# A change to a kernel

A Trainium2 kernel in Tile for eight cores. Each change is traced through the code before it is run; then its result is given, and at the end why.

## The inputs

From the reference program:

~~~python
D_MODEL = 1024
BATCH = 1
SEQ = 512
DEPTH = 2
GRID_W = 64
CTX_LEN = 256
EPS = 1e-6
N_MOD = 6
ATTN_HEADS = 8
ATTN_KV_HEADS = 2
HEAD_DIM = 64
AXIS_DIM = HEAD_DIM // 2
ROPE_THETA = 10000.0
Q_BLOCK = 128
SSM_HEADS = 8
SSM_HEAD_DIM = 64
SSM_D_INNER = SSM_HEADS * SSM_HEAD_DIM
SSM_GROUPS = 2
SSM_STATE = 64
SSM_CONV_W = 3
SSM_CHUNK = 128
SSM_CONV_DIM = SSM_D_INNER + 2 * SSM_GROUPS * SSM_STATE
Q_DIM = ATTN_HEADS * HEAD_DIM
KV_DIM = ATTN_KV_HEADS * HEAD_DIM
IDX_K = Q_DIM
IDX_V = IDX_K + KV_DIM
IDX_Z = IDX_V + KV_DIM
IDX_XBC = IDX_Z + SSM_D_INNER
IDX_DT = IDX_XBC + SSM_CONV_DIM
IN_PROJ_DIM = IDX_DT + 2 * SSM_HEADS
MIX_OUT_DIM = Q_DIM + SSM_D_INNER
SC_CONV_W = 3
FFN_HIDDEN = -(-(8 * D_MODEL) // (3 * 256)) * 256
N_EVEN = (DEPTH + 1) // 2
N_ODD = DEPTH // 2
kernel_name = "hybrid_gqa_ssd_shortconv_dit_block"
~~~

The reference program's inputs, by name, type and shape, before any split over the cores:

~~~text
x: bfloat16 [1, 512, 1024]
c: bfloat16 [1, 1024]
ctx: bfloat16 [1, 256, 1024]
c_ctx: bfloat16 [1024]
ada_w: bfloat16 [2, 1024, 6144]
ada_b: bfloat16 [2, 6144]
norm_mix: bfloat16 [2, 1024]
norm_ffn: bfloat16 [2, 1024]
ffn_w_gate: bfloat16 [2, 1024, 2816]
ffn_w_up: bfloat16 [2, 1024, 2816]
ffn_w_down: bfloat16 [2, 2816, 1024]
hy_w_in: bfloat16 [1, 1024, 2064]
hy_q_norm: bfloat16 [1, 64]
hy_k_norm: bfloat16 [1, 64]
hy_conv_w: bfloat16 [1, 3, 768]
hy_conv_b: bfloat16 [1, 768]
hy_dt_bias: bfloat16 [1, 2, 8]
hy_a_log: bfloat16 [1, 2, 8]
hy_d_skip: bfloat16 [1, 8]
hy_ssm_norm: bfloat16 [1, 512]
hy_w_out: bfloat16 [1, 1024, 1024]
sc_w_in: bfloat16 [1, 1024, 3072]
sc_conv_w: bfloat16 [1, 3, 1024]
sc_w_out: bfloat16 [1, 1024, 1024]
final_norm: bfloat16 [1024]
~~~

## The kernel

This version passes the check below. Parts that the changes do not touch are left out, as marked.

~~~python
# ... lines 1 to 3 stand in the diff
BF = mybir.dt.bfloat16
F32 = mybir.dt.float32
# ... lines 6 to 12 stand in the diff
SHARE = {
    "YOA": "wo", "YOB": "sco", "H2A": "Hl", "wgu1": "wa2", "wd1": "wa1", "scw": "W", "H3A": "H1A", "H3B": "H1B",
    "part0A": "pT", "slots0A": "wa0", "part0B": "rope", "slots0B": "sel",
    "part1A": "pT", "slots1A": "wa0", "part1B": "rope", "slots1B": "sel",
    "sgA": "rq", "sgB": "vds", "gbs": "qc1", "usA": "qg", "usB": "WG", "yoA": "qc2", "yoB": "rs", "MB": "tmp0",
    "hidA": "qsq", "hidB": "bxT", "x3A": "x0A", "x3B": "x0B",
}
def input_shard_spec():
    return {
# ... lines 22 to 32 left out
def rope_tables():
    t = np.arange(512)
    row, col = (t // 64).astype(np.float32), (t % 64).astype(np.float32)
    inv = (1.0 / (10000.0 ** (np.arange(0, 32, 2, dtype=np.float32) / np.float32(32)))).astype(np.float32)
    ang = np.concatenate([row[:, None] * inv, col[:, None] * inv], -1).astype(np.float32)
# ... lines 38 to 54 left out
def small_constants():
# ... lines 56 to 64 left out
    return np.concatenate([np.eye(128, dtype=np.float32), blk, rot] + masks, 1)
class InOrder:
    def __init__(self, tc, engine):
        self.tc, self.engine, self.strict = tc, engine, True
    def __getattr__(self, name):
        method = getattr(self.engine, name)
        def call(*args, **kwargs):
            ins = method(*args, **kwargs)
            return self.tc.keep_in_program_order(ins) if self.strict else ins
        return call
def kernel(tc, ins, outs):
    nc = tc.nc
    P = nc.gpsimd
    PE, V, S = InOrder(tc, nc.tensor), InOrder(tc, nc.vector), InOrder(tc, nc.scalar)
    PE.strict = False
    out = outs[0]
    np_bf = mybir.dt.np(BF)
    cst_d = nc.inline_tensor(np.ascontiguousarray(constants()), name="cst_table")
    sel_d = nc.inline_tensor(np.ascontiguousarray(row_selectors().astype(np_bf)), name="sel_table")
    rope_d = nc.inline_tensor(np.ascontiguousarray(rope_tables()), name="rope_table")
    csb_d = nc.inline_tensor(np.ascontiguousarray(small_constants().astype(np_bf)), name="csb_table")
# ... lines 86 to 94 stand in the diff
            return psa.tile([128, 512], F32, name="bank")
        def bankb():
            return psa.tile([128, 1024], BF, name="bank")
        def bank2():
            return psb.tile([128, 1024], F32, name="bank2")
        def table(name):
            S.preload_act_table_set(name)
        def warm(ps, n):
            for _ in range(n):
                tc.keep_in_program_order(PE.matmul(ps, onesb[:], warmb[:], start=True, stop=True))
        LOGEXP, SILU = "natural_log_exp_and_others", "silu_and_others"
        dma, dma2 = InOrder(tc, nc.sync).dma_start, S.dma_start
        def after(load, ins):
            tc.add_manual_dep(
                load.ins,
                ins.ins.name,
                mybir.DependencyInfo(mybir.DependencyClass.Sync, mybir.DependencyReason.DATA),
                reason="bulk load behind an exchange",
            )
        def gather(pieces, kind="repeat"):
            outs_ = [p[1] for p in pieces]
            with tc.collective(replica_groups=G8, shared_outs=outs_, sems=len(pieces)) as cc:
                for (make, o, i, pat), sem in zip(pieces, cc.sems):
                    if make is not None:
                        make()
                    inc = cc.remote_dma_broadcast_einops(o, i, remote_sem=sem, **{kind: pat})
                    cc.wait_inc(sem, inc, acquire=[o])
                return cc.last_trigger
        table(LOGEXP)
        wa0 = T([128, 2048], BF, "wa0")
        dma(out=wa0[:], in_=ins["ada_w"][0, :, 0:2048])
        cc2 = T([128, 2], BF, "cc2")
        dma2(out=cc2[:, 0:1], in_=ins["c"].rearrange("a p -> p a"))
        dma2(out=cc2[:, 1:2], in_=ins["c_ctx"].rearrange("(p a) -> p a", a=1))
# ... lines 129 to 131 left out
        dma(out=xr[64:96], in_=ins["ctx"][0])
        pid = nc.sync.partition_id()
        grp = pid // 4
        dma(out=xr[0:64], in_=ins["x"][0, bass.ds(pid * 64, 64), :])
        vec1 = T([128, 128], BF, "vec1")
        dma2(out=vec1[0:96], in_=ins["ada_b"].rearrange("l (r p) -> (l r) p", p=128))
        dma2(out=vec1[96:112], in_=ins["norm_mix"].rearrange("l (r p) -> (l r) p", p=128))
        dma2(out=vec1[112:128], in_=ins["norm_ffn"].rearrange("l (r p) -> (l r) p", p=128))
        wv = ins["hy_w_in"][0].rearrange("(k p) n -> p k n", p=128)
# ... lines 141 to 159 stand in the diff
        P.dma_start(out=vec2[32:40, 64:128], in_=ins["hy_ssm_norm"][0].rearrange("(r p) -> r p", p=64))
        bs = T([128, 8], BF, "bs")
        P.dma_start(out=bs[:, 0:2], in_=ins["hy_dt_bias"][0].rearrange("a b -> (a b)").partition_broadcast(128))
# ... lines 163 to 175 stand in the diff
        onesf = T([128, 128], F32, "onesf")
        V.memset(onesf[:], 1.0)
        warmb = T([128, 512], BF, "warmb")
        V.memset(warmb[:], 1.0)
        epst = T([128, 1], F32, "epst")
        V.memset(epst[:], EPS)
        def rsqrt(dst, src, n):
            S.activation(dst, src, AF.Ln, bias=epst[0 : dst.shape[0]], scale=1.0 / n)
            S.activation(dst, dst, AF.Exp, scale=-0.5)
        ce = T([128, 2], F32, "ce")
        S.activation(ce[:], cc2[:], AF.Exp, scale=-1.0)
        V.tensor_scalar_add(ce[:], ce[:], 1.0)
        V.reciprocal(ce[:], ce[:])
        cs = T([128, 2], BF, "cs")
        V.tensor_tensor(cs[:], cc2[:], ce[:], OP.mult)
        pa = bank()
        for j in range(16):
            PE.matmul(pa[:, 2 * j : 2 * j + 2], wa0[:, j * 128 : j * 128 + 128], cs[:], start=True, stop=True)
# ... lines 194 to 197 left out
        S.activation(junk[:], xr[:], AF.Square, accum_out=ssx[:])
        rsx = T([96, 1], F32, "rsx")
        rsqrt(rsx[:], ssx[:], 1024)
        dfull = T([96, 96], F32, "dfull")
        V.tensor_scalar(dfull[:], eyeb[0:96, 0:96], rsx[:], None, OP.mult)
# ... lines 203 to 206 left out
        after(w_first, gather([(None, MA[:], ma[:], "R p f -> S p R f")]))
        xn = bank2()
# ... lines 209 to 213 left out
        tp = bankb()
        PE.transpose(tp[:, 0:128], vec1[:], eyeb)
        V.tensor_copy(vT[:], tp[:, 0:128])
# ... lines 217 to 222 left out
        V.tensor_reduce(mo[:].rearrange("p m k w -> p (m k w)"), MA[:].rearrange("p r f -> p f r"), AX.X, OP.add)
        S1 = T([128, 8, 2], F32, "S1")
        B1 = T([128, 8, 2], F32, "B1")
        V.tensor_tensor(S1[:], mo[:, 1], b1[:].unsqueeze(2).to_broadcast([128, 8, 2]), OP.add)
        V.tensor_tensor(S1[:], S1[:], nmix[:, 0, :].unsqueeze(2).to_broadcast([128, 8, 2]), OP.mult)
        V.tensor_tensor(B1[:], mo[:, 0], adab[:, 0, 0, :].unsqueeze(2).to_broadcast([128, 8, 2]), OP.add)
# ... lines 229 to 232 left out
        def h0(k0, k1, w):
            a, b, Hd = ((0, 64, Hl), (64, 96, Hc))[w]
            def f():
                n = [128, k1 - k0, b - a]
                V.tensor_tensor(tmp0[:, k0:k1, a:b], xnv[:, k0:k1, a:b], S1[:, k0:k1, w : w + 1].to_broadcast(n), OP.mult)
                V.tensor_tensor(ho[:, k0:k1, a:b], tmp0[:, k0:k1, a:b], B1[:, k0:k1, w : w + 1].to_broadcast(n), OP.add)
            return f, Hd[:, k0:k1], ho[:, k0:k1, a:b], "R p k f -> S p k R f"
        trig0 = gather([h0(0, 2, 0), h0(0, 4, 1), h0(2, 4, 0), h0(4, 6, 0), h0(4, 8, 1), h0(6, 8, 0)])
        rope = T([128, 1024], F32, "rope")
        after(dma(out=rope[:], in_=rope_d[:]), trig0)
        cstt = T([128, 256], F32, "cstt")
        dma(out=cstt[:], in_=cst_d[:])
        sel = T([48, 15, 128], BF, "sel")
        dma(out=sel[:].rearrange("p r n -> p (r n)"), in_=sel_d[:])
        wa1 = T([128, 4096], BF, "wa1")
        wa2 = T([128, 6144], BF, "wa2")
        for j in range(2):
            dma(out=wa1[:, j * 2048 : j * 2048 + 2048], in_=ins["ada_w"][0, :, 2048 + j * 2048 : 4096 + j * 2048])
        for j in range(3):
            dma(out=wa2[:, j * 2048 : j * 2048 + 2048], in_=ins["ada_w"][1, :, j * 2048 : j * 2048 + 2048])
        wo = T([128, 8, 1024], BF, "wo")
        wgu, wd = [], []
        def load_up(l):
            wgu.append(T([128, 2, 8, 352], BF, f"wgu{l}"))
            first = dma(out=wgu[l][:, 0], in_=ins["ffn_w_gate"][l].rearrange("(k p) n -> p k n", p=128))
            dma(out=wgu[l][:, 1], in_=ins["ffn_w_up"][l].rearrange("(k p) n -> p k n", p=128))
            return first
        def load_down(l):
            wd.append(T([128, 3, 1024], BF, f"wd{l}"))
            first = dma(out=wd[l][:, 0:2, :], in_=ins["ffn_w_down"][l, 0:256].rearrange("(k p) n -> p k n", p=128))
            dma(out=wd[l][0:96, 2, :], in_=ins["ffn_w_down"][l, 256:352])
            return first
        dma(out=wo[0:64], in_=ins["hy_w_out"][0, 0:512].rearrange("(r p) n -> p r n", p=64))
        dma(out=wo[64:128], in_=ins["hy_w_out"][0, 512:1024].rearrange("(r p) n -> p r n", p=64))
        upf, lof = cstt[:, 0:128], cstt[:, 128:256]
        rcos, rsin = rope[:, 0:512], rope[:, 512:1024]
        xps = bank()
        xpv = xps[:].rearrange("p (k h t) -> p k h t", k=8, h=2)
        for k in range(8):
            PE.matmul(xps[:, k * 64 : k * 64 + 64], xr[0:64, k * 128 : k * 128 + 128], eyeb[0:64, 0:64], start=True, stop=True)
# ... lines 273 to 302 stand in the diff
        gu = T([128, 514], BF, "gu")
        for t, n in ((pl, 514), (pc, 258), (pz, 514), (gu, 514)):
            P.memset(t[:, 0:1], 0.0)
            P.memset(t[:, n - 1 : n], 0.0)
        qT = T([65, 512], BF, "qT")
        kT = T([65, 768], BF, "kT")
        P.memset(kT[64:65, :], 1.0)
        vb = T([128, 6, 128], BF, "vb")
        P.memset(vb[:, :, 64:128], 1.0)
        PE.strict = True
        qkp, vtp, bxl, czp = bank(), bank(), bank(), bank()
        nq, cx = bank2(), bank2()
        qkc, bxc = cx[:, 0:256], cx[:, 512:768]
        vtv = vtp[:, 0:396].rearrange("p (t n) -> p t n", t=6)
        lat = lambda k: Hl[:, k].rearrange("p r f -> p (r f)")
        ctx_ = lambda k: Hc[:, k].rearrange("p r f -> p (r f)")
        def in_qk(k):
            PE.matmul(qkp[:], W[:, k, 0:128], lat(k), start=(k == 0), stop=(k == 7))
            PE.matmul(qkc, W[:, k, 0:128], ctx_(k), start=(k == 0), stop=(k == 7))
        def in_v(k):
            for i in range(6):
                tok = lat(k)[:, i * 128 : i * 128 + 128] if i < 4 else ctx_(k)[:, (i - 4) * 128 : (i - 3) * 128]
                PE.matmul(vtv[:, i, :], tok, W[:, k, 128:194], start=(k == 0 and i == 0), stop=(k == 7), skip_group_check=True)
        def in_bx(k):
            PE.matmul(bxl[:], W[:, k, 194:322], lat(k), start=(k == 0), stop=(k == 7))
            PE.matmul(bxc, W[:, k, 194:322], ctx_(k), start=(k == 0), stop=(k == 7))
        def in_cz(k):
            PE.matmul(czp[:], W[:, k, 322:450], lat(k), start=(k == 0), stop=(k == 7))
        warm(qkp[:], NWARM)
        for k in range(2):
            in_qk(k)
            in_v(k)
            in_bx(k)
# ... lines 336 to 341 stand in the diff
        S.activation(qsq[:, 0:512], qkp[:], AF.Square)
        S.activation(qsq[:, 512:768], qkc, AF.Square)
        gq = v2[:, 19:20]
        qg = T([128, 768], BF, "qg")
        V.tensor_scalar(qg[:, 0:512], qkp[:], gq, None, OP.mult)
        V.tensor_scalar(qg[64:128, 512:768], qkc[64:128], gq[64:128], None, OP.mult)
        qc1 = T([128, 512], F32, "qc1")
        P.tensor_tensor(qc1[:], qg[:, 0:512], rcos, OP.mult)
        PE.matmul(nq[:, 0:512], blk, qsq[:, 0:512], start=True, stop=True)
        PE.matmul(nq[:, 512:768], blk, qsq[:, 512:768], start=True, stop=True)
        rot = bank()
        PE.matmul(rot[:], rotm, qg[:, 0:512], start=True, stop=True)
        dtr = T([128, 6, 2], F32, "dtr")
        V.tensor_tensor(dtr[:], vtv[:, :, 64:66], bs[:, 0:2].unsqueeze(1).to_broadcast([128, 6, 2]), OP.add)
        dta = T([128, 6, 2], F32, "dta")
        V.scalar_tensor_tensor(dta[:], dtr[:], -1.0, dtr[:], OP.mult, OP.max)
        V.tensor_copy(vb[:, :, 0:64], vtv[:, :, 0:64])
        rq = T([128, 768], F32, "rq")
        rsqrt(rq[:], nq[:, 0:768], 64)
        S.activation(dta[:], dta[:], AF.Exp, scale=-1.0)
        S.activation(dta[:], dta[:], AF.Ln, bias=onesf[:, 0:1])
        qc2 = T([128, 512], F32, "qc2")
        V.tensor_tensor(qc2[:], rot[:], rsin, OP.mult)
        V.tensor_tensor(qc2[:], qc2[:], qc1[:], OP.add)
        V.tensor_tensor(kT[0:64, 0:512], qc2[64:128], rq[64:128, 0:512], OP.mult)
        P.tensor_tensor(kT[0:64, 512:768], qg[64:128, 512:768], rq[64:128, 512:768], OP.mult)
        V.tensor_tensor(qT[0:64, :], qc2[0:64], rq[0:64, 0:512], OP.mult)
        nm = T([128, 4], F32, "nm")
        def rowmax(i):
            sp_ = bank2()
# ... lines 372 to 376 left out
        S.copy(pz[:, 1:513], czp[:])
# ... lines 378 to 381 left out
        da = T([128, 6, 2], F32, "da")
        V.scalar_tensor_tensor(dt[:], dtr[:], 0.0, dta[:], OP.max, OP.add)
        V.tensor_scalar(lnd[:], dt[:], 1e-18, None, OP.max)
        S.activation(lnd[:], lnd[:], AF.Ln)
        table(SILU)
        V.scalar_tensor_tensor(da[:], dt[:], -1.0, na[:].unsqueeze(1).to_broadcast([128, 6, 2]), OP.mult, OP.mult)
        rowmax(0)
        for k in range(6, 8):
            in_bx(k)
        zs = T([128, 512], F32, "zs")
        S.activation(zs[64:128], pz[64:128, 1:513], AF.Silu)
        S.copy(pl[:, 1:513], bxl[:])
        S.copy(pc[:, 1:257], bxc)
# ... lines 395 to 411 stand in the diff
        pk = T([128, 16], F32, "pk")
        V.tensor_copy(pk[:, 0:8].rearrange("p (d t) -> p d t", d=2), acol[:, 0:2, 0:4])
        V.tensor_scalar(pk[:, 8:16].rearrange("p (d t) -> p d t", d=2), adj[:, :, 0:4], -1.0, None, OP.mult)
        p48 = T([128, 3, 16], BF, "p48")
        for j in range(2):
            V.tensor_copy(p48[:, j, :], pk[:])
# ... lines 418 to 438 stand in the diff
        S.activation(xbl[:], yl[:], AF.Silu, bias=v2[:, 11:12])
        S.activation(xbc[:], yc, AF.Silu, bias=v2[:, 11:12])
# ... lines 441 to 450 stand in the diff
            PE.matmul(D[:], sel[:, d, :], rA[:].rearrange("p c n -> p (c n)"), start=False, stop=False)
# ... lines 452 to 457 stand in the diff
        decay(1, nbb)
        R = bank()
        PE.matmul(R[:], sel[:, 2, :], rA[:].rearrange("p c n -> p (c n)"), start=True, stop=True)
        ER = T([128, 512], BF, "ER")
        S.activation(ER[:], R[:], AF.Exp)
        tpm = psb.tile([128, 2048], BF, name="bank2")
        for i in range(4):
            PE.transpose(tpm[0:1, i * 128 : i * 128 + 128], nmb[:, i : i + 1], eyeb)
        V.tensor_copy(qT[64:65, :], tpm[0:1, 0:512])
        tpb = bankb()
        for i in range(6):
            src = xbl[:, i * 128 : i * 128 + 128] if i < 4 else xbc[:, (i - 4) * 128 : (i - 3) * 128]
            PE.transpose(tpb[:, i * 128 : i * 128 + 128], src, eyeb)
        bxT = T([128, 6, 128], BF, "bxT")
        V.tensor_copy(bxT[:], tpb[:, 0:768].rearrange("p (t n) -> p t n", t=6))
        opb = bank2()
        op_ = opb[:, 0:512]
        ssb = bank2()
# ... lines 476 to 478 left out
        def keys(j):
            sp_ = bank()
            PE.matmul(sp_[:], kT[:, j * 128 : j * 128 + 128], qT[:], start=True, stop=True)
            S.activation(pT[:, j, :], sp_[:], AF.Exp)
# ... lines 483 to 487 left out
        P.tensor_tensor(Wm[:], E[:, 0, :], E[:, 1, :], OP.add)
        xw = T([128, 6, 2, 64], BF, "xw")
        for d in range(2):
            V.tensor_tensor(xw[:, :, d, :], bxT[:, :, 64:128], wS[:, d, :].unsqueeze(2).to_broadcast([128, 6, 64]), OP.mult)
# ... lines 492 to 495 left out
        for i in range(5):
            PE.matmul(stv[0:64, i, :], bxT[:, FCH[i], 0:64], xw[:, FCH[i], 0, :], start=True, stop=True)
            PE.matmul(stv[64:128, i, :], bxT[:, BCH[i], 0:64], xw[:, BCH[i], 1, :], start=True, stop=True)
# ... lines 499 to 502 left out
        Cs = T([128, 512], BF, "Cs")
        for j in range(1, 5):
            V.scalar_tensor_tensor(Hs[:, j, :], Hs[:, j - 1, :], cd2[:, j : j + 1], stv[:, j, :], OP.mult, OP.add)
            P.tensor_copy(Hb[64:128, 4 - j, :], Hs[64:128, j, :])
            if j == 1:
                V.tensor_tensor(Cs[:], C2[:], ER[:], OP.mult)
            if j == 2:
                V.tensor_tensor(WG[:], gp, Wm[:], OP.mult)
# ... lines 511 to 524 stand in the diff
        keys(5)
        yp = bank()
        for c in range(4):
            cc_ = slice(c * 128, c * 128 + 128)
            PE.matmul(yp[64:128, cc_], bxT[:, c, 64:128], WG[:, cc_], start=True, stop=False)
            PE.matmul(yp[64:128, cc_], Hb[:, c, :], Cs[:, cc_], start=False, stop=True)
        values(4)
        values(5)
# ... lines 533 to 535 left out
        V.scalar_tensor_tensor(ysk[64:128], xbl[64:128], dsk[64:128], yp[64:128], OP.mult, OP.add)
        V.tensor_tensor(mixv[64:128], ysk[64:128], zs[64:128], OP.mult)
        rs = T([64, 512], F32, "rs")
        S.activation(rs[:], op_[64:128], AF.Ln)
        S.activation(rs[:], rs[:], AF.Exp, scale=-1.0)
        V.tensor_tensor(mixv[0:64], op_[0:64], rs[:], OP.mult)
        Mv = T([128, 80], F32, "Mv")
        V.tensor_reduce(Mv[:], MB[:].rearrange("p r f -> p f r"), AX.X, OP.add)
        V.tensor_tensor(Mv[:], Mv[:], vT[:, 16:96], OP.add)
        M0 = Mv[:, 0:32].rearrange("p (m k) -> p m k", m=4)
        M1 = Mv[:, 32:80].rearrange("p (m k) -> p m k", m=6)
        def scale_vec(name, sc, nrm):
            t = T([128, 8], F32, name)
            V.scalar_tensor_tensor(t[:], sc, 1.0, nrm, OP.add, OP.mult)
            return t[:]
        A0f = scale_vec("A0f", M0[:, 2, :], nffn[:, 0, :])
        A1m = scale_vec("A1m", M1[:, 1, :], nmix[:, 1, :])
        A1f = scale_vec("A1f", M1[:, 4, :], nffn[:, 1, :])
        mx = T([128, 8, 64], BF, "mx")
        mxy = T([128, 8, 64], BF, "mxy")
        mixs = mix[:].rearrange("p s h i -> p s (h i)")
        trig1 = gather(
            [
                (None, mxy[64:128], mixs[64:128], "R p S f -> S p R f"),
                (None, mx[0:64], mixs[0:64], "R p S f -> S p R f"),
            ],
            kind="rearrange",
        )
        after(load_up(0), trig1)
        load_down(0)
        sqm = T([128, 8, 64], BF, "sqm")
# ... lines 567 to 573 stand in the diff
            PE.matmul(gsv, onesb[64:128, 0:64], sqv[64:128, h], start=(h == 0), stop=(h == 3))
        gr = T([128, 2, 64], F32, "gr")
        rsqrt(gr[64:128], gsv, 256)
# ... lines 577 to 600 stand in the diff
            hsb = T([128, 8, 32], BF, "hsb" + "AB"[h])
            Hn = T([128, 8, 8, 32], BF, name + "AB"[h])
            def mk(k0, k1):
                def f():
                    V.tensor_tensor(xa[:, k0:k1], xa[:, k0:k1], r[:, k0:k1], OP.mult)
                    V.tensor_tensor(hsb[:, k0:k1], xa[:, k0:k1], bk(B)[:, k0:k1], OP.add)
# ... lines 607 to 615 stand in the diff
                for i, (a, b_) in enumerate(sz):
                    m = b_ - a
                    for w in range(2):
                        PE.matmul(gb[i][0:m, w * 256 : w * 256 + 256], wgu[l][:, w, k, a:b_], Hn[:, :, k, :], start=(k == 0 and w == 0), stop=(k == 7), skip_group_check=True)
            table(SILU)
            hid = T([128, 3, 256], BF, "hid" + "AB"[h])
            sg = T([128, 3, 256], F32, "sg" + "AB"[h])
            for i, (a, b_) in enumerate(sz):
                m = b_ - a
                S.activation(sg[0:m, i, :], gb[i][0:m, 0:256], AF.Silu)
# ... lines 626 to 743 stand in the diff
~~~

## The check

Each version is built for the chip and then run in the instruction-level simulator with its race detector on. The run must end, and the outputs must be finite and agree with the reference within bounds. A version can fail by a data race, a semaphore race, a deadlock, NaN or inf, wrong values, a read of memory that it has not written, or a refusal by the build. The simulator fills memory that was never written with NaN and refuses most reads of bytes that still belong to an earlier tile. Tile gives a tile its slot at its first write; tiles of one tag take their slots in the order in which the code first writes them, while other ready work may be reordered; a deadlock over slots is found when the kernel is built.

## Change 1, to the kernel above

~~~diff
--- before.py
+++ after.py
@@ -1,3 +1,4 @@
+from contextlib import ExitStack
 import numpy as np
 import concourse.bass as bass
 from concourse import mybir
@@ -6,7 +7,7 @@
 AF = mybir.ActivationFunctionType
 OP = mybir.AluOpType
 AX = mybir.AxisListType
-NWARM = 12
+NWARM = 9
 G8 = [list(range(8))]
 EPS = 1e-6
 ALL = ("core_a", "core_b", "hbm")
@@ -86,9 +87,11 @@
     oh_d = nc.inline_tensor(np.eye(8, dtype=np.float32), name="onehot_table")
     with (
         tc.sbuf_pool(name="sb", bufs=1) as sb,
-        tc.psum_pool(name="psa", bufs=4) as psa,
-        tc.psum_pool(name="psb", bufs=2) as psb,
+        ExitStack() as front,
+        ExitStack() as back,
     ):
+        psa = front.enter_context(tc.psum_pool(name="psa", bufs=4))
+        psb = front.enter_context(tc.psum_pool(name="psb", bufs=2))
         def T(shape, dt, name):
             return sb.tile(shape, dt, name=SHARE.get(name, name))
         def bank():
@@ -141,19 +144,10 @@
         W = T([128, 8, 450], BF, "W")
         dma(out=W[:, :, 0:64], in_=wv[:, :, bass.ds(pid * 64, 64)])
         dma(out=W[:, :, 64:128], in_=wv[:, :, bass.ds(grp * 64 + 512, 64)])
-        dma(out=W[:, :, 128:192], in_=wv[:, :, bass.ds(grp * 64 + 640, 64)])
+        cw = ins["hy_conv_w"][0]
+        cb = ins["hy_conv_b"]
         vec2 = T([40, 128], BF, "vec2")
         V.memset(vec2[:], 1.0)
-        cw = ins["hy_conv_w"][0]
-        cb = ins["hy_conv_b"]
-        dma(out=vec2[8:11, 0:64], in_=cw[:, bass.ds(grp * 64 + 512, 64)])
-        dma(out=vec2[8:11, 64:128], in_=cw[:, bass.ds(pid * 64, 64)])
-        dma(out=vec2[11:12, 0:64], in_=cb[:, bass.ds(grp * 64 + 512, 64)])
-        dma(out=vec2[11:12, 64:128], in_=cb[:, bass.ds(pid * 64, 64)])
-        dma(out=vec2[12:15, 0:64], in_=cw[:, bass.ds(grp * 64 + 640, 64)])
-        dma(out=vec2[15:16, 0:64], in_=cb[:, bass.ds(grp * 64 + 640, 64)])
-        dma(out=vec2[15:16, 64:128], in_=cb[:, bass.ds(grp * 64 + 640, 64)])
-        dma(out=vec2[16:19], in_=ins["sc_conv_w"][0][:, bass.ds(pid * 128, 128)])
         P.dma_start(out=vec2[0:8], in_=ins["final_norm"].rearrange("(r p) -> r p", p=128))
         P.dma_start(out=vec2[19:20, 0:64], in_=ins["hy_q_norm"][:, :])
         P.dma_start(out=vec2[19:20, 64:128], in_=ins["hy_k_norm"][:, :])
@@ -163,13 +157,24 @@
         P.dma_start(out=bs[:, 2:4], in_=ins["hy_a_log"][0].rearrange("a b -> (a b)").partition_broadcast(128))
         P.dma_start(out=bs[:, 4:5], in_=ins["hy_d_skip"][0].partition_broadcast(128))
         wdt = T([128, 8, 2, 8], BF, "wdt")
-        w_first = dma(out=wdt[:].rearrange("p k d h -> p k (d h)"), in_=wv[:, :, 2048:2064])
+        w_first = dma(out=W[:, :, 128:192], in_=wv[:, :, bass.ds(grp * 64 + 640, 64)])
+        dma(out=wdt[:].rearrange("p k d h -> p k (d h)"), in_=wv[:, :, 2048:2064])
         oh = T([128, 8], F32, "oh")
         dma(out=oh[:], in_=oh_d[bass.ds(pid, 1), :].rearrange("a b -> (a b)").partition_broadcast(128))
         dma(out=W[:, :, 194:258], in_=wv[:, :, bass.ds(grp * 64 + 1792, 64)])
         dma(out=W[:, :, 258:322], in_=wv[:, :, bass.ds(pid * 64 + 1280, 64)])
         dma(out=W[:, :, 322:386], in_=wv[:, :, bass.ds(grp * 64 + 1920, 64)])
         dma(out=W[:, :, 386:450], in_=wv[:, :, bass.ds(pid * 64 + 768, 64)])
+        dma(out=vec2[8:11, 0:64], in_=cw[:, bass.ds(grp * 64 + 512, 64)])
+        dma(out=vec2[8:11, 64:128], in_=cw[:, bass.ds(pid * 64, 64)])
+        dma(out=vec2[11:12, 0:64], in_=cb[:, bass.ds(grp * 64 + 512, 64)])
+        dma(out=vec2[11:12, 64:128], in_=cb[:, bass.ds(pid * 64, 64)])
+        dma(out=vec2[12:15, 0:64], in_=cw[:, bass.ds(grp * 64 + 640, 64)])
+        dma(out=vec2[15:16, 0:64], in_=cb[:, bass.ds(grp * 64 + 640, 64)])
+        dma(out=vec2[15:16, 64:128], in_=cb[:, bass.ds(grp * 64 + 640, 64)])
+        dma(out=vec2[16:19], in_=ins["sc_conv_w"][0][:, bass.ds(pid * 128, 128)])
+        fnb = T([32, 1024], BF, "fnb")
+        dma(out=fnb[:], in_=ins["final_norm"][:].partition_broadcast(32))
         eyeb, blk, rotm, nfb, nbb = (csbt[:, i * 128 : i * 128 + 128] for i in range(5))
         onesb = T([128, 128], BF, "onesb")
         V.memset(onesb[:], 1.0)
@@ -273,30 +278,11 @@
         x0 = [T([128, 8, 32], F32, "x0" + "AB"[h]) for h in range(2)]
         for h in range(2):
             S.copy(x0[h][:], xpv[:, :, h])
-        v2 = T([128, 40], F32, "v2")
-        tp = bankb()
-        PE.transpose(tp[:, 0:40], vec2[:], eyeb[0:40, 0:40])
-        V.tensor_copy(v2[:], tp[:, 0:40])
-        fnorm = v2[:, 0:8]
-        V.tensor_scalar(v2[0:64, 19:20], v2[0:64, 19:20], 0.125, None, OP.mult)
         wdm = T([128, 8, 2, 8], F32, "wdm")
         V.tensor_tensor(wdm[:], wdt[:], oh[:].unsqueeze(1).unsqueeze(1).to_broadcast([128, 8, 2, 8]), OP.mult)
         wds = T([128, 8, 2], F32, "wds")
         V.tensor_reduce(wds[:], wdm[:], AX.X, OP.add)
         V.tensor_copy(W[:, :, 192:194], wds[:])
-        def diags(name, np_, col, dup=1):
-            t = T([np_, 3, dup, np_], BF, name)
-            for j in range(3):
-                for w in range(dup):
-                    V.tensor_scalar(t[:, j, w, :], eyeb[0:np_, 0:np_], v2[0:np_, col + j : col + j + 1], None, OP.mult)
-            return t[:].rearrange("p j w n -> p j (w n)")
-        dgl = diags("dgl", 128, 8)
-        dgz = diags("dgz", 64, 12, 2)
-        dgs = diags("dgs", 128, 16)
-        na = T([128, 2], F32, "na")
-        S.activation(na[:], bs[:, 2:4], AF.Exp)
-        dsk = T([128, 1], F32, "dsk")
-        V.tensor_copy(dsk[:], bs[:, 4:5])
         pl = T([128, 514], BF, "pl")
         pc = T([128, 258], BF, "pc")
         pz = T([128, 514], BF, "pz")
@@ -336,6 +322,26 @@
             in_cz(k)
         for k in range(2, 8):
             in_qk(k)
+        v2 = T([128, 40], F32, "v2")
+        tp = bankb()
+        PE.transpose(tp[:, 0:40], vec2[:], eyeb[0:40, 0:40])
+        V.tensor_copy(v2[:], tp[:, 0:40])
+        eye = T([128, 128], F32, "eye")
+        P.tensor_copy(eye[:], eyeb)
+        V.tensor_scalar(v2[0:64, 19:20], v2[0:64, 19:20], 0.125, None, OP.mult)
+        def diags(name, np_, col, dup=1):
+            t = T([np_, 3, dup, np_], BF, name)
+            for j in range(3):
+                for w in range(dup):
+                    V.tensor_scalar(t[:, j, w, :], eyeb[0:np_, 0:np_], v2[0:np_, col + j : col + j + 1], None, OP.mult)
+            return t[:].rearrange("p j w n -> p j (w n)")
+        dgl = diags("dgl", 128, 8)
+        dgz = diags("dgz", 64, 12, 2)
+        dgs = diags("dgs", 128, 16)
+        na = T([128, 2], F32, "na")
+        S.activation(na[:], bs[:, 2:4], AF.Exp)
+        dsk = T([128, 1], F32, "dsk")
+        V.tensor_copy(dsk[:], bs[:, 4:5])
         for k in range(2, 8):
             in_v(k)
         qsq = T([128, 768], BF, "qsq")
@@ -395,17 +401,13 @@
         cvt = bank()
         yc = cvt[:, 0:256]
         cv = cvt[:, 400:424].rearrange("p (a t) -> p a t", a=4)
-        cv2 = cvt[:, 424:429]
         FCH, BCH = (4, 5, 0, 1, 2), (5, 4, 3, 2, 1)
+        daT = da[:].rearrange("p t d -> p d t")
         PE.matmul(cv[:, 0, :], upf, da[:, :, 0], start=True, stop=True)
         PE.matmul(cv[:, 1, :], lof, da[:, :, 1], start=True, stop=True)
-        PE.matmul(cv[:, 2, :], onesf[:], da[:, :, 0], start=True, stop=True)
-        PE.matmul(cv[:, 3, :], onesf[:], da[:, :, 1], start=True, stop=True)
-        for i in range(5):
-            PE.matmul(cv2[0:64, i : i + 1], onesf[:, 0:64], da[:, FCH[i], 0:1], start=True, stop=True)
-            PE.matmul(cv2[64:128, i : i + 1], onesf[:, 0:64], da[:, BCH[i], 1:2], start=True, stop=True)
-        ac = T([128, 29], F32, "ac")
-        V.tensor_copy(ac[:], cvt[:, 400:429])
+        PE.matmul(cv[:, 2:4, :], onesf[:], daT, start=True, stop=True)
+        ac = T([128, 24], F32, "ac")
+        V.tensor_copy(ac[:], cvt[:, 400:424])
         acol = ac[:, 0:24].rearrange("p (a t) -> p a t", a=4)
         adj = T([128, 2, 6], F32, "adj")
         V.tensor_tensor(adj[:], acol[:, 0:2, :], lnd[:].rearrange("p t d -> p d t"), OP.subtract)
@@ -418,21 +420,26 @@
             V.tensor_tensor(pk[:] if j == 0 else p48[:, 2, :], pk[:], p48[:, j, :], OP.subtract)
         wS = T([128, 2, 6], F32, "wS")
         V.tensor_tensor(wS[:], acol[:, 2:4, :], adj[:], OP.subtract)
+        cd2 = T([128, 5], F32, "cd2")
+        P.tensor_copy(cd2[0:64, 0:2], acol[0:64, 2, 4:6])
+        P.tensor_copy(cd2[0:64, 2:5], acol[0:64, 2, 0:3])
+        for i in range(5):
+            P.tensor_copy(cd2[64:128, i : i + 1], acol[64:128, 3, BCH[i] : BCH[i] + 1])
         rowmax(1)
         def conv(dg, src, ps, n, **kw):
             for j in range(3):
                 PE.matmul(ps, dg[:, j, :], src[:, j : j + n], start=(j == 0), stop=(j == 2), **kw)
         yl = bank()
         conv(dgl, pl, yl[:], 512)
-        conv(dgl, pc, yc, 256)
-        yz = bank()
-        conv(dgz, pz[0:64], yz[:], 512)
         t48 = bankb()
         PE.transpose(t48[0:48, 0:128], p48[:].rearrange("p a b -> p (a b)"), eyeb)
         r48 = T([48, 128], BF, "r48")
         V.tensor_copy(r48[:], t48[0:48, 0:128])
         rA = T([48, 4, 128], BF, "rA")
         V.tensor_tensor(rA[:], r48[:].unsqueeze(1).to_broadcast([48, 4, 128]), sel[:, 11:15, :], OP.mult)
+        conv(dgl, pc, yc, 256)
+        yz = bank()
+        conv(dgz, pz[0:64], yz[:], 512)
         xbl = T([128, 512], BF, "xbl")
         xbc = T([128, 256], BF, "xbc")
         C2 = T([128, 512], BF, "C2")
@@ -441,10 +448,15 @@
         S.activation(C2[:], yz[:], AF.Silu, bias=v2[:, 15:16])
         table(LOGEXP)
         rowmax(2)
+        pb_ = bank()
+        def ada(j0, j1):
+            for j in range(j0, j1):
+                wt = wa1[:, j * 128 : j * 128 + 128] if j < 32 else wa2[:, (j - 32) * 128 : (j - 31) * 128]
+                PE.matmul(pb_[:, j : j + 1], wt, cs[:, 0:1], start=True, stop=True)
+        ada(0, 40)
         E = T([128, 2, 512], BF, "E")
         S.activation(wS[:], wS[:], AF.Exp)
-        cd2 = T([128, 5], F32, "cd2")
-        S.activation(cd2[:], ac[:, 24:29], AF.Exp)
+        S.activation(cd2[:], cd2[:], AF.Exp)
         def decay(d, mk):
             D = bank()
             PE.matmul(D[:], eyeb, mk.unsqueeze(1).to_broadcast([128, 4, 128]), start=True, stop=False)
@@ -452,6 +464,11 @@
             PE.matmul(D[:], r48[:], sel[:, 3 + 4 * d : 7 + 4 * d, :].rearrange("p c n -> p (c n)"), start=False, stop=True)
             S.activation(E[:, d, :], D[:], AF.Exp)
         rowmax(3)
+        ada(40, 80)
+        mb = T([128, 80], F32, "mb")
+        S.copy(mb[:], pb_[:, 0:80])
+        MB = T([128, 8, 80], F32, "MB")
+        gather([(None, MB[:], mb[:], "R p f -> S p R f")])
         nmb = T([128, 4], BF, "nmb")
         V.tensor_copy(nmb[:], nm[:])
         decay(0, nfb)
@@ -511,14 +528,6 @@
         V.tensor_copy(Hb[0:64], Hs[0:64, 1:5, :])
         values(1)
         keys(3)
-        pb_ = bank()
-        for j in range(80):
-            wt = wa1[:, j * 128 : j * 128 + 128] if j < 32 else wa2[:, (j - 32) * 128 : (j - 31) * 128]
-            PE.matmul(pb_[:, j : j + 1], wt, cs[:, 0:1], start=True, stop=True)
-        mb = T([128, 80], F32, "mb")
-        S.copy(mb[:], pb_[:, 0:80])
-        MB = T([128, 8, 80], F32, "MB")
-        gather([(None, MB[:], mb[:], "R p f -> S p R f")])
         values(2)
         keys(4)
         values(3)
@@ -567,7 +576,12 @@
         S.activation(sqm[64:128], mxy[64:128], AF.Square)
         mxg = T([128, 8, 64], F32, "mxg")
         V.tensor_tensor(mxg[64:128], mxy[64:128], v2[64:128, 32:40].unsqueeze(2).to_broadcast([64, 8, 64]), OP.mult)
+        front.close()
+        psc = back.enter_context(tc.psum_pool(name="psc", bufs=8))
+        def bank():
+            return psc.tile([128, 512], F32, name="bank")
         gs = bank()
+        warm(gs[:], 5)
         sqv = sqm[:].rearrange("p (g h) t -> p h g t", g=2)
         gsv = gs[64:128, 0:128].rearrange("p (g t) -> p g t", g=2)
         for h in range(4):
@@ -577,24 +591,33 @@
         for g in range(2):
             V.tensor_tensor(mx[64:128, g * 4 : g * 4 + 4], mxg[64:128, g * 4 : g * 4 + 4], gr[64:128, g : g + 1, :].to_broadcast([64, 4, 64]), OP.mult)
         bk = lambda a: a.unsqueeze(2).to_broadcast([128, 8, 32])
-        def proj_res(wt, act, gate, res, name):
-            ps = bank()
-            for kf in range(8):
-                for r in range(8):
-                    PE.matmul(ps[:, kf * 64 : kf * 64 + 64], wt[:, r, kf * 128 : kf * 128 + 128], act[:, r, :], start=(r == 0), stop=(r == 7))
-            pv = ps[:].rearrange("p (k h t) -> p k h t", k=8, h=2)
+        def proj_res(wt, act, gate, res, name, fill):
+            ps = [bank(), bank()]
+            warm(ps[0][:], fill)
             xo = [T([128, 8, 32], F32, name + "AB"[h]) for h in range(2)]
-            for h in range(2):
-                V.tensor_tensor(xo[h][:], pv[:, :, h], bk(gate), OP.mult)
-                V.tensor_tensor(xo[h][:], xo[h][:], res[h][:], OP.add)
+            for j in range(2):
+                for kf in range(4 * j, 4 * j + 4):
+                    o = (kf - 4 * j) * 64
+                    for r in range(8):
+                        PE.matmul(ps[j][:, o : o + 64], wt[:, r, kf * 128 : kf * 128 + 128], act[:, r, :], start=(r == 0), stop=(r == 7))
+                pv = ps[j][:, 0:256].rearrange("p (k h t) -> p k h t", k=4, h=2)
+                jj = slice(4 * j, 4 * j + 4)
+                for h in range(2):
+                    V.tensor_tensor(xo[h][:, jj], pv[:, :, h], bk(gate)[:, jj], OP.mult)
+                    V.tensor_tensor(xo[h][:, jj], xo[h][:, jj], res[h][:, jj], OP.add)
             return xo
-        def norm_gather(xo, A, B, h, name, sp):
+        def norm_stats(xo, A, h, sp):
             xa = T([128, 8, 32], F32, "xa" + "AB"[h])
-            P.tensor_tensor(xa[:], xo[:], bk(A), OP.mult)
             sq_ = T([128, 8, 32], BF, "sq" + "AB"[h])
-            S.activation(sq_[:], xo[:], AF.Square)
-            for k in range(8):
-                PE.matmul(sp, onesb[:], sq_[:, k, :], start=(k == 0), stop=(k == 7))
+            for j in range(2):
+                jj = slice(4 * j, 4 * j + 4)
+                S.activation(sq_[:, jj], xo[:, jj], AF.Square)
+                P.tensor_tensor(xa[:, jj], xo[:, jj], bk(A)[:, jj], OP.mult)
+            def mm():
+                for k in range(8):
+                    PE.matmul(sp, onesb[:], sq_[:, k, :], start=(k == 0), stop=(k == 7))
+            return xa, mm
+        def norm_gather(xa, sp, B, h, name):
             rt = T([128, 32], F32, "rn" + "AB"[h])
             rsqrt(rt[:], sp, 1024)
             r = rt[:].unsqueeze(1).to_broadcast([128, 8, 32])
@@ -607,9 +630,19 @@
                 return f
             t = gather([(mk(4 * j, 4 * j + 4), Hn[:, :, 4 * j : 4 * j + 4, :], hsb[:, 4 * j : 4 * j + 4, :], "R p k f -> S p R k f") for j in range(2)])
             return Hn, t
+        def norm_both(x, A, B, name, fill):
+            got = []
+            for h in range(2):
+                sp = bank()
+                xa, mm = norm_stats(x[h], A, h, sp[:, 0:32])
+                warm(sp[:, 0:512], fill[h])
+                mm()
+                got.append(norm_gather(xa, sp[:, 0:32], B, h, name))
+            return got
         sz = [(0, 128), (128, 256), (256, 352)]
-        def ffn_up(l, Hn, h, hooks={}):
+        def ffn_up(l, Hn, h, hooks={}, fill=0):
             gb = [bank() for _ in range(3)]
+            warm(gb[0][:], fill)
             for k in range(8):
                 if k in hooks:
                     hooks[k]()
@@ -626,118 +659,133 @@
                 V.tensor_tensor(hid[0:m, i, :], gb[i][0:m, 256:512], sg[0:m, i, :], OP.mult)
             table(LOGEXP)
             return hid
-        def ffn_down(l, hid, h):
-            part = T([128, 2, 8, 4, 32], BF, f"part{l}" + "AB"[h])
-            slots = T([128, 2, 8, 128], BF, f"slots{l}" + "AB"[h])
+        def ffn_down(l, hid, h, gate):
+            part = T([128, 4, 8, 2, 32], BF, f"part{l}" + "AB"[h])
+            slots = T([128, 8, 4, 64], BF, f"slots{l}" + "AB"[h])
             def mk(j):
                 def f():
-                    ps = bank2()
-                    for kk in range(4):
-                        kf = 4 * j + kk
+                    ps = bank()
+                    for kk in range(2):
+                        kf = 2 * j + kk
                         for i, (a, b_) in enumerate(sz):
                             m = b_ - a
                             PE.matmul(ps[:, kk * 256 : kk * 256 + 256], wd[l][0:m, i, kf * 128 : kf * 128 + 128], hid[0:m, i, :], start=(i == 0), stop=(i == 2))
-                    for q, eng in ((0, S.copy), (1, V.tensor_copy)):
-                        src = ps[:].rearrange("p (k s f) -> p s k f", k=4, s=8)
-                        eng(part[:, j, 4 * q : 4 * q + 4], src[:, 4 * q : 4 * q + 4])
+                    if j % 2 == 0:
+                        g = gate[:, 2 * j : 2 * j + 2].unsqueeze(1).unsqueeze(3).to_broadcast([128, 8, 2, 32])
+                        V.tensor_tensor(part[:, j], ps[:].rearrange("p (k s f) -> p s k f", k=2, s=8), g, OP.mult)
+                    else:
+                        for kk in range(2):
+                            kf = 2 * j + kk
+                            S.activation(part[:, j, :, kk, :], ps[:, kk * 256 : kk * 256 + 256].rearrange("p (s f) -> p s f", s=8), AF.Copy, scale=gate[:, kf : kf + 1])
                 return f
-            t = gather([(mk(j), slots[:, j], part[:, j].rearrange("p s k f -> p s (k f)"), "R p S f -> S p R f") for j in range(2)], kind="rearrange")
+            t = gather([(mk(j), slots[:, :, j, :], part[:, j].rearrange("p s k f -> p s (k f)"), "R p S f -> S p R f") for j in range(4)], kind="rearrange")
             return slots, t
-        def ffn_sum(slots, gate, res, h, name, ps):
+        def ffn_sum(slots, res, h, name):
             xo = T([128, 8, 32], F32, name + "AB"[h])
-            for j in range(2):
-                for r in range(8):
-                    PE.matmul(ps[:, j * 128 : j * 128 + 128], eyeb, slots[:, j, r, :], start=(r == 0), stop=(r == 7))
-            for j in range(2):
-                jj = slice(4 * j, 4 * j + 4)
-                V.tensor_tensor(xo[:, jj], ps[:, j * 128 : j * 128 + 128].rearrange("p (k f) -> p k f", k=4), bk(gate)[:, jj], OP.mult)
-                V.tensor_tensor(xo[:, jj], xo[:, jj], res[:, jj], OP.add)
+            ps = bank()
+            for r in range(8):
+                PE.matmul(ps[:, 0:256], eyeb, slots[:, r].rearrange("p j f -> p (j f)"), start=(r == 0), stop=(r == 7))
+            pv = ps[:, 0:256].rearrange("p (k f) -> p k f", k=8)
+            for jj in (slice(0, 4), slice(4, 8)):
+                V.tensor_tensor(xo[:, jj], pv[:, jj], res[:, jj], OP.add)
             return xo
-        def ffn_pipeline(l, HA, HB, gate, res, finish):
-            got = {}
-            hidA = ffn_up(l, HA, 0)
-            sA, trig = ffn_down(l, hidA, 0)
-            if l == 0:
-                after(load_up(1), trig)
-            def sum_a():
-                got["ps"] = bank()
-                got["x"] = ffn_sum(sA, gate, res[0], 0, "x2" if l == 0 else "x4", got["ps"])
-            def finish_a():
-                got["h"] = finish(got["x"], 0, got["ps"][:, 256:512])
-            hidB = ffn_up(l, HB, 1, {5: sum_a, 7: finish_a} if l == 0 else {})
-            sB, _ = ffn_down(l, hidB, 1)
-            if l == 1:
-                sum_a()
-                finish_a()
-            def finish_b():
-                ps = bank()
-                x = ffn_sum(sB, gate, res[1], 1, "x2" if l == 0 else "x4", ps)
-                return x, finish(x, 1, ps[:, 256:512])
-            return got["x"], got["h"], finish_b
-        x1 = proj_res(wo, mx, M0[:, 0, :], x0, "x1")
-        HA, _ = norm_gather(x1[0], A0f, M0[:, 1, :], 0, "H1", bank()[:, 0:32])
-        HB, trig2 = norm_gather(x1[1], A0f, M0[:, 1, :], 1, "H1", bank()[:, 0:32])
+        x1 = proj_res(wo, mx, M0[:, 0, :], x0, "x1", 4)
+        (HA, _), (HB, trig2) = norm_both(x1, A0f, M0[:, 1, :], "H1", (3, 3))
         scw = T([128, 8, 3, 128], BF, "scw")
         scv = ins["sc_w_in"][0].rearrange("(k p) (m n) -> p k m n", p=128, m=3)
         for m in range(3):
             l_ = dma(out=scw[:, :, m, :], in_=scv[:, :, m, bass.ds(pid * 128, 128)])
             if m == 0:
                 after(l_, trig2)
-        fin0 = lambda x, h, ps: norm_gather(x, A1m, M1[:, 0, :], h, "H2", ps[:, 0:32])
         load_down(1)
-        x2A, (H2A, trig3), finish_b = ffn_pipeline(0, HA, HB, M0[:, 3, :], x1, fin0)
+        got = {}
+        def sum_0a():
+            x = got["x2A"] = ffn_sum(sA, x1[0], 0, "x2")
+            got["sp"] = bank()
+            got["xa"], got["mm"] = norm_stats(x, A1m, 0, got["sp"][:, 0:32])
+        hidA = ffn_up(0, HA, 0, fill=3)
+        sA, trig = ffn_down(0, hidA, 0, M0[:, 3, :])
+        after(load_up(1), trig)
+        hidB = ffn_up(0, HB, 1, {5: sum_0a, 7: lambda: got["mm"]()})
+        H2A, trig3 = norm_gather(got["xa"], got["sp"][:, 0:32], M1[:, 0, :], 0, "H2")
+        sB, _ = ffn_down(0, hidB, 1, M0[:, 3, :])
+        sco = T([128, 8, 1024], BF, "sco")
+        scov = ins["sc_w_out"][0].rearrange("(k p) n -> p k n", p=128)
+        after(dma(out=sco[:, 0:4], in_=scov[:, 0:4]), trig3)
         gbs = T([128, 512], F32, "gbs")
-        def sc_in(Hn, h):
-            ps = bank2()
-            reg = {2: ps[:, 0:256], 1: ps[:, 256:512], 0: ps[:, 512:768]}
+        def sc_in(Hn, h, fill):
+            pu, pv_ = bank(), bank()
+            warm(pu[:], fill)
+            reg = {2: pu[:, 0:256], 1: pv_[:, 0:256], 0: pv_[:, 256:512]}
             for k in range(8):
                 for m in (2, 1, 0):
-                    PE.matmul(reg[m], scw[:, k, m, :], Hn[:, :, k, :], start=(k == 0 and m != 1), stop=(k == 7), skip_group_check=True)
+                    PE.matmul(reg[m], scw[:, k, m, :], Hn[:, :, k, :], start=(k == 0 and m != 0), stop=(k == 7), skip_group_check=True)
             us = T([128, 256], F32, "us" + "AB"[h])
             S.copy(us[:], reg[2])
             half = lambda t: t.rearrange("p (s h i) -> p h s i", s=8, h=2)[:, h]
             flat = lambda t: t.rearrange("p (s i) -> p s i", s=8)
             V.tensor_tensor(half(gu[:, 1:513]), flat(reg[1]), flat(us[:]), OP.mult)
             S.copy(half(gbs[:]), flat(reg[0]))
-        sc_in(H2A, 0)
-        x2B, (H2B, trigh) = finish_b()
-        sco = T([128, 8, 1024], BF, "sco")
-        after(dma(out=sco[:], in_=ins["sc_w_out"][0].rearrange("(k p) n -> p k n", p=128)), trigh)
-        sc_in(H2B, 1)
+        sc_in(H2A, 0, 0)
+        x2B = ffn_sum(sB, x1[1], 1, "x2")
+        sp = bank()
+        xa, mm = norm_stats(x2B, A1m, 1, sp[:, 0:32])
+        warm(sp[:], 3)
+        mm()
+        H2B, trigh = norm_gather(xa, sp[:, 0:32], M1[:, 0, :], 1, "H2")
+        after(dma(out=sco[:, 4:8], in_=scov[:, 4:8]), trigh)
+        sc_in(H2B, 1, 8)
         cp = bank()
         conv(dgs, gu, cp[:], 512)
         yb = T([128, 8, 2, 32], BF, "yb")
         V.tensor_tensor(yb[:].rearrange("p s h i -> p (s h i)"), gbs[:], cp[:], OP.mult)
         my = T([128, 8, 64], BF, "my")
         gather([(None, my[:], yb[:].rearrange("p s h i -> p s (h i)"), "R p S f -> S p R f")], kind="rearrange")
-        x3 = proj_res(sco, my, M1[:, 2, :], [x2A, x2B], "x3")
-        HA, _ = norm_gather(x3[0], A1f, M1[:, 3, :], 0, "H3", bank()[:, 0:32])
-        HB, _ = norm_gather(x3[1], A1f, M1[:, 3, :], 1, "H3", bank()[:, 0:32])
-        def final(x4, h, sp):
-            xfb = T([128, 8, 32], BF, "hsb" + "AB"[h])
-            V.tensor_tensor(xfb[:], x4[:], bk(fnorm), OP.mult)
-            sq_ = T([128, 8, 32], BF, "sq" + "AB"[h])
-            S.activation(sq_[:], x4[:], AF.Square)
-            for k in range(8):
-                PE.matmul(sp[0:32, 0:1], sq_[:, k, :], onesb[:, 0:1], start=(k == 0), stop=(k == 7))
-            tpo = psb.tile([128, 2048], BF, name="bank2")
-            for k in range(8):
-                PE.transpose(tpo[0:32, k * 128 : k * 128 + 128], xfb[:, k, :], eyeb)
-            r4 = T([32, 1], F32, "r4" + "AB"[h])
-            rsqrt(r4[:], sp[0:32, 0:1], 1024)
-            yo = T([32, 1024], BF, "yo" + "AB"[h])
-            YO = T([32, 8, 1024], BF, "YO" + "AB"[h])
-            def mk(q):
-                def f():
-                    o, i = yo[:, q * 512 : q * 512 + 512], tpo[0:32, q * 512 : q * 512 + 512]
-                    if q == 0:
-                        S.activation(o, i, AF.Copy, scale=r4[:])
-                    else:
-                        V.tensor_scalar(o, i, r4[:], None, OP.mult)
-                return f
-            gather([(mk(q), YO[:, :, q * 512 : q * 512 + 512], yo[:, q * 512 : q * 512 + 512], "R p f -> S p R f") for q in range(2)])
-            ov = out[0].rearrange("(r h p) d -> h p r d", h=2, p=32)[h]
-            for q in range(2):
-                dma(out=ov[:, :, q * 512 : q * 512 + 512], in_=YO[:, :, q * 512 : q * 512 + 512])
-        _, _, finish_b = ffn_pipeline(1, HA, HB, M1[:, 5, :], x3, final)
-        finish_b()
+        x3 = proj_res(sco, my, M1[:, 2, :], [got["x2A"], x2B], "x3", 6)
+        (HA, _), (HB, _) = norm_both(x3, A1f, M1[:, 3, :], "H3", (3, 3))
+        def final_sum(h):
+            xf = [bank(), bank()]
+            ss = T([32, 2], F32, "ss" + "AB"[h])
+            sqj = T([32, 512], BF, "sqj" + "AB"[h])
+            def residual():
+                for k in range(8):
+                    PE.matmul(xf[k // 4][0:32, k % 4 * 128 : k % 4 * 128 + 128], x3[h][:, k, :], eye[:], start=(k % 4 == 0), stop=False, skip_group_check=True)
+            def total(slots):
+                for k in range(8):
+                    o = xf[k // 4][0:32, k % 4 * 128 : k % 4 * 128 + 128]
+                    for r in range(8):
+                        PE.matmul(o, slots[:, r, k // 2, k % 2 * 32 : k % 2 * 32 + 32], eyeb, start=False, stop=(r == 7), skip_group_check=True)
+                    if k % 4 == 3:
+                        S.activation(sqj[:], xf[k // 4][0:32], AF.Square, accum_out=ss[:, k // 4 : k // 4 + 1])
+                    if k == 3:
+                        V.tensor_scalar(ss[:, 0:1], ss[:, 0:1], 1.0 / 1024, EPS, OP.mult, OP.add)
+            def finish():
+                r4 = T([32, 1], F32, "r4" + "AB"[h])
+                S.activation(r4[:], ss[:, 1:2], AF.Ln, bias=ss[:, 0:1], scale=1.0 / 1024)
+                S.activation(r4[:], r4[:], AF.Exp, scale=-0.5)
+                yo = T([32, 1024], BF, "yo" + "AB"[h])
+                YO = T([32, 8, 1024], BF, "YO" + "AB"[h])
+                def mk(q):
+                    def f():
+                        c = slice(q * 512, q * 512 + 512)
+                        V.scalar_tensor_tensor(yo[:, c], xf[q][0:32], r4[:], fnb[:, c], OP.mult, OP.mult)
+                    return f
+                gather([(mk(q), YO[:, :, q * 512 : q * 512 + 512], yo[:, q * 512 : q * 512 + 512], "R p f -> S p R f") for q in range(2)])
+                ov = out[0].rearrange("(r h p) d -> h p r d", h=2, p=32)[h]
+                for q in range(2):
+                    dma(out=ov[:, :, q * 512 : q * 512 + 512], in_=YO[:, :, q * 512 : q * 512 + 512])
+            return residual, total, finish
+        hidA = ffn_up(1, HA, 0, fill=3)
+        sA, _ = ffn_down(1, hidA, 0, M1[:, 5, :])
+        fa = []
+        def final_a():
+            fa.extend(final_sum(0))
+            fa[0]()
+            fa[1](sA)
+        hidB = ffn_up(1, HB, 1, {5: final_a})
+        fa[2]()
+        sB, _ = ffn_down(1, hidB, 1, M1[:, 5, :])
+        residual, total, finish = final_sum(1)
+        residual()
+        total(sB)
+        finish()
~~~

### Trace

1. Hunks in the diff's order.
 - Import of `ExitStack`; `NWARM` goes from 12 to 9.
 - `psa` (4) and `psb` (2) enter an `ExitStack` named `front`; `back` is added.
 - The `vec2` row loads on the sync queue move behind the `W` loads. `w_first` becomes the `W[:, :, 128:192]` load. `fnb` [32,1024] BF is new.
 - `v2`, its `tp = bankb()`, the `diags`, `na` and `dsk` move from before `qkp` to after `in_qk(2..7)`. `eye` F32 is new.
 - `cv` rows 2 and 3 become one matmul over `daT`; `cv2` goes; `ac` shrinks to 24 columns; `cd2` is built by `P.tensor_copy`.
 - `conv(dgl, pc, ...)` and `yz` move behind `t48`.
 - `pb_`, the 80 ada matmuls, `mb`, `MB` and its gather move earlier.
 - `front.close()`, then pool `psc` with 8 banks; `bank` is redefined.
 - `proj_res`, the norm helpers, `ffn_down` (4 pieces), `ffn_sum`, `sc_in` and the final stage are rewritten.

2. PSUM space. `psa` has four tiles of 512 F32, which is 2048 bytes, one bank each. `psb` has two of 1024 F32, two banks each. That is 4 + 4 = 8 banks. The Trainium skill's page on PSUM gives 8 banks of 2 KiB per partition, so no ninth bank exists while `front` is open. `bankb()` returns `psa.tile([128, 1024], BF, name="bank")`, also 2048 bytes and also under the name "bank", so it draws on the same four slots as `bank()`.

3. Loads. Does anything read `vec2` or `W` before its moved load? `vec2` is first read by `PE.transpose(tp[:, 0:40], vec2[:], ...)`, traced after all its loads, and `V.memset(vec2[:], 1.0)` still precedes the row loads. `W[:, :, 128:192]` is first read in `in_v(0)`, also later. `after(w_first, gather(...))` puts that load and what follows it on the sync queue behind the first exchange. That exchange's inputs come from `wa0` and `xr`, whose loads are traced before `w_first`. No cycle is formed by the printed lines here.

4. The moved `v2` block, counting "bank" slots. Before it, `xps` is read by `S.copy(x0[h][:], xpv[:, :, h])`, so its slot can return with no reference to `v2`. Then `qkp, vtp, bxl, czp = bank(), bank(), bank(), bank()`. First writes:
 - `warm(qkp[:], NWARM)`: `qkp` takes one slot.
 - Trip k = 0: `in_qk(0)` writes `qkp`, `in_v(0)` takes a slot for `vtp`, `in_bx(0)` takes one for `bxl`, `in_cz(0)` takes one for `czp`. Four of four are held.
 - Trip k = 1 accumulates into the same four.
 - `for k in range(2, 8): in_qk(k)` ends with `stop=(k == 7)` on `qkp`.
 - Next comes `tp = bankb()` and its transpose, the fifth live tile of a four-slot tag.

5. Which of the four can come back before that transpose? Take `qkp` first, since its matmuls are finished. Its readers are `S.activation(qsq[:, 0:512], qkp[:], AF.Square)` and `V.tensor_scalar(qg[:, 0:512], qkp[:], gq, None, OP.mult)`. A slot is released after all accessors, so the second one counts. Its scalar is `gq = v2[:, 19:20]`. `v2` is written by `V.tensor_copy(v2[:], tp[:, 0:40])`, and `tp` by the transpose that waits for a slot. The chain is: transpose of `tp` → slot of `qkp` → `qg` → `v2` → transpose of `tp`. It is a closed circle of data dependencies alone; no engine ordering is needed for it.

6. Does one of the other three slots break the circle?
 - `vtp`: its accumulation is completed by `for k in range(2, 8): in_v(k)`, traced after the transpose. `PE.strict = True` was set just before `qkp`, so those matmuls are kept behind the transpose. Its readers `V.tensor_tensor(dtr[:], vtv[:, :, 64:66], ...)` and `V.tensor_copy(vb[:, :, 0:64], ...)` are also behind the `v2` copy on the strict `V`.
 - `bxl`: `in_bx(6)` and `in_bx(7)` are printed after `rowmax(0)`, and `S.copy(pl[:, 1:513], bxl[:])` after those. These matmuls stand later on PE than the transpose, and the copy reads what they write.
 - `czp`: its reader `S.copy(pz[:, 1:513], czp[:])` comes after `rowmax` is defined. Where `in_cz` trips beyond k = 1 are traced is left out, but they too are issued by strict PE after the transpose, since the printed code up to the transpose covers only `range(2)`; `in_cz(7)` carries the `stop`.
 So none of the four can be freed first.

7. Could `tp` be written before the four? Tiles of one tag are first written in code order, and `tp` comes fifth, behind `czp`. The earlier placement was different: `tp` was written and copied before `qkp` existed, so it took a slot and gave it back. The move turned a short-lived predecessor into a tile that needs a fifth slot. Could it sit in `psb`? `bankb` names `psa`. The circle stays.

8. Later banks, assuming that point were passed. In order: `cvt`, `yl`, `t48`, `yz`, `pb_`. `pb_` waits for one release, that of `cvt`, whose readers are the `ac` copy and the `xbc` Silu; neither reads `pb_`. The Silu's input needs only `conv(dgl, pc, yc, 256)`, issued earlier. That one resolves.

9. `cd2` operands. `P.tensor_copy` reads `acol`, a view of `ac` in SBUF; the PSUM page forbids GpSimd only on PSUM. Partitions 0-63 take chunks 4, 5, 0, 1, 2 of row 2, matching `FCH`; partitions 64-127 take `BCH[i]` of row 3. All 5 columns are written before `S.activation(cd2[:], cd2[:], AF.Exp)`.

10. Pool swap. `front.close()` is traced after the last printed use of `psa` and `psb` tiles. Later code calls only the new `bank`; `bankb` and `bank2` do not appear after it. `psc` is 8 banks of 2048 bytes, the whole of PSUM.

11. `ffn_down` shapes: `part` is 4·8·2·32 = 2048 BF elements, the same 4096 bytes as before; `slots` is 8·4·64 = 2048 as well. The piece `slots[:, :, j, :]` is [128,8,64], against `part[:, j]` flattened to [128,8,64]. They agree. In `total`, `k // 2` picks the piece and `k % 2 * 32` the half, matching `kf = 2 * j + kk`.

12. Final stage operands: `V.scalar_tensor_tensor(yo[:, c], xf[q][0:32], r4[:], fnb[:, c], ...)` has one PSUM tensor input, and `fnb` is loaded. `sc_in` starts only with m = 2 in `pu` and m = 1 in `pv_`; region 0 then finds its bits cleared by the start on the same bank and overwrites.

13. Weighing. The only fault found is the slot circle of steps 4 to 7. It depends on no timing: four slots, five live tiles, and the first release that could help reads data derived from the fifth. It is met when the scheduler allocates slots, before anything runs. The forecast is a deadlock over the "bank" slots, found when the kernel is built.

Verdict before the run: it deadlocks (chance of passing: 3 in 100).

### Result

The version deadlocked.

~~~text
concourse.bass_interp.DeadlockException: Deadlock detected!
Tile bank_363 (needed by I-364, InstMatmult from kernel.py::73) is waiting for a slot of tag 'bank' (without tag= or offset=, a tile's tag is its name) of pool 'psa' (bufs=4); all of that tag's slots are held by bank_313, bank_314, bank_315, bank_316.
If the tiles on a line above must be live at the same time, raise bufs= for their tag or give some of them another tag.
Core 0, ins I-365, InstTensorCopy from kernel.py::73 deadlocked waiting for instruction I-364, InstMatmult from kernel.py::73 to complete in instruction I-365
Core 0, ins I-368, InstTensorScalarPtr from kernel.py::73 deadlocked waiting for instruction I-365, InstTensorCopy from kernel.py::73 to complete in instruction I-368
Core 0, ins I-374, InstTensorScalarPtr from kernels/tile_own_eb51f512662
~~~

## Trying a fix

Steps 4 to 7 found this: bank_363 is `tp`, I-364 its transpose, I-365 the `v2` copy; bank_313 to bank_316 are `qkp`, `vtp`, `bxl`, `czp`. The message is cut at its end. `tp` needs a slot outside `psa`; `psb` has one until `nq` is written.

~~~diff
--- before.py
+++ after.py
@@ -324,5 +324,5 @@
             in_qk(k)
         v2 = T([128, 40], F32, "v2")
-        tp = bankb()
+        tp = psb.tile([128, 2048], BF, name="bank2")
         PE.transpose(tp[:, 0:40], vec2[:], eyeb[0:40, 0:40])
         V.tensor_copy(v2[:], tp[:, 0:40])
~~~

At the transpose only `cx` holds a "bank2" slot, since `nq` is first written after `qsq`. `tp` takes the other slot, and the `v2` copy frees it for `nq`. `qg` can then release `qkp` for `rot`. No PSUM is added, and the tile has the form of `tpm`. The remaining risk is a fault in the rewritten later stages, which the deadlock hid; the printed bank counts there close. Chance of passing: 80 in 100.

The patched version passed the check.

The run confirms that the slot circle is gone and that the rest of the change passes the check; the patched version was not run on a chip. The patch cures the fault. It adds one order: the first matmul into `nq` may now have to wait for the `v2` copy. Another place, which was not run, is behind `in_v(2..7)`, with the `dtr` and `vb` reads of `vtp` ahead of the `v2` copy. That only `cx` holds a slot rests partly on left-out lines about `xn`.

## Why change 1 failed

Tile frees a slot only after all accessors of its tile; the count of four slots comes from the code. For `czp` the printed lines give a firmer reason than step 6 does: `S.copy(pz[:, 1:513], czp[:])` stands on strict S behind the `Exp` on `dta`, which comes from `dtr`, and strict V puts `dtr` behind the copy into `v2`. In the passing kernel `tp` stood before `qkp`, so its slot came back.

On a chip. The build stops while the instructions are being ordered, so no program exists and nothing reaches a chip.

The trace in hindsight. The forecast was right, by the right cause; steps 4 to 7 decided it. The message settles the count; that `qkp` is freed only through `gq` is read from the code.

Recounting finds two slips, and neither bears on the forecast. Step 3 takes the first exchange's inputs from `wa0` and `xr`; the printed matmuls into `pa` read `wa0` and `cs`, which comes from `cc2`, and no printed line leads from `xr` to `ma`. The loads of `cc2` also stand before `w_first`, so the conclusion of that step holds. Step 8 leaves out `rot`, the first bank after `tp`, and ties `pb_` to the release of `cvt`, though any free slot of the tag would serve, such as that of `t48` after the copy into `r48`. Step 6 rested partly on left-out lines for `czp`; the message confirms that slot as held.

The failing version never ran, and its message says nothing of steps 8 to 12; the patched version keeps those lines and passed.

To carry over. When a short-lived tile is moved past the first writes of longer-lived tiles of the same tag, count the live tiles against `bufs`. If the moved tile needs one slot more and keeps its tag and `bufs`, at least one held slot must be released without waiting for the moved tile, whether through its data, through the tag's order of first writes or through the order kept on an engine.
